# A change to a kernel

A Trainium2 kernel in Tile. Each change is traced through the code before it is run; then its result is given, and at the end why.

## The inputs

From the reference program:

~~~python
D_MODEL = 1024
BATCH = 1
SEQ = 256
DEPTH = 1
CHUNK = 64
EPS = 1e-6
ROPE_THETA = 10000.0
A_HEADS = 8
A_DK = 64
A_DV = 64
CONV_K = 4
B_HEADS = 8
B_KV_HEADS = 2
B_HD = 64
IDX_HEADS = 8
IDX_HD = 64
TOPK_MAX = 256
N_GROUPS = 4
EXPERTS_PER_GROUP = 4
N_EXPERTS = N_GROUPS * EXPERTS_PER_GROUP
TOPK_IN_GROUP = 2
D_EXPERT = 256
A_QK_W = A_HEADS * A_DK
A_V_W = A_HEADS * A_DV
B_Q_W = B_HEADS * B_HD
B_KV_W = B_KV_HEADS * B_HD
CONV_W = 2 * A_QK_W + A_V_W
IN_SPLITS = (
    ("a_q", A_QK_W), ("a_k", A_QK_W), ("a_v", A_V_W), ("a_z", A_V_W),
    ("a_beta", A_HEADS), ("a_alpha", A_HEADS),
    ("b_q", B_Q_W), ("b_k", B_KV_W), ("b_v", B_KV_W),
    ("i_q", IDX_HEADS * IDX_HD), ("i_k", IDX_HD), ("i_w", IDX_HEADS),
    ("gate_a", D_MODEL), ("gate_b", D_MODEL),
)
D_IN = sum(n for _, n in IN_SPLITS)
PLE_DIM = 256
HG_HEADS = 4
HG_DK = 128
HG_DV = 128
HG_KW = HG_HEADS * HG_DK
HG_VW = HG_HEADS * HG_DV
HG_CHUNK = 64
FOX_HEADS = 8
FOX_DH = 64
FOX_BLOCK = 128
def setup_inputs(seed=0):
    out = dict(first_inputs(seed))
    for name, value in second_inputs(seed + 1).items():
        if name != "x":
            out[name + "_2"] = value
    return out
def setup_inputs(seed=0):
    import zlib
    import numpy as np
    out = dict(_drawn_inputs(seed))
    spreads = {}
    factors = {'b_gate': 7.952,
     'a_norm_g': 3.815,
     'norm2_g': 2.89,
     'b_router_expert': 4.98,
     'norm_mix_g_2': 5.257,
     'hg_lb_logits_2': 8.0,
     'hg_onorm_g_2': 8.0,
     'fox_q_norm_g_2': 8.0,
     'fox_k_norm_g_2': 8.0,
     'norm_ffn_g_2': 15.409,
     'norm_ple_g_2': 200.0,
     'w_ple_gate_2': 23.808,
     'p_2': 8.0,
     'w_ple_proj_2': 8.0}
    for name, (base, spread) in spreads.items():
        noise = np.random.default_rng([zlib.crc32(name.encode()), seed]).standard_normal(out[name].shape)
        drawn = base * np.exp(spread * noise) if base else spread * noise
        out[name] = jnp.asarray(drawn.astype(out[name].dtype))
    for name, factor in factors.items():
        out[name] = (out[name] * factor).astype(out[name].dtype)
    return out
~~~

## The kernel

This version passes the check below. Parts that the changes do not touch are left out, as marked.

~~~python
from contextlib import ExitStack
import numpy as np
import concourse.bass as bass
import concourse.tile as tile
from concourse import mybir
from concourse._compat import with_exitstack
F32 = mybir.dt.float32
F32R = mybir.dt.float32r
I32 = mybir.dt.int32
AF = mybir.ActivationFunctionType
ALU = mybir.AluOpType
AX = mybir.AxisListType
PSUM = bass.MemoryType.PSUM
S = 256
D = 1024
EPS = 1e-6
NEG = -1e30
CAP = 64
NE = 16
DFF = 2816
RAW = 1024
def _constants():
    p = np.arange(128)
    c = {}
    same = (p[:, None] // 64) == (p[None, :] // 64)
# ... lines 26 to 32 left out
    j = np.arange(64)
    pm = p % 64
    c["inc"] = pm[:, None] <= j[None, :]
    c["str"] = pm[:, None] < j[None, :]
    c["mb"] = (pm[:, None] // 16) == np.arange(4)[None, :]
    c["xm"] = (p[:, None] % 32) // 16 == np.arange(2)[None, :]
    c["eye16"] = np.broadcast_to(np.eye(16).reshape(1, 256), (128, 256))
    for s in (16, 32):
        c[f"m{s}"] = ((pm[:, None] // (2 * s)) == (j[None, :] // (2 * s))) & (
            pm[:, None] % (2 * s) >= s) & (j[None, :] % (2 * s) < s)
    for s in (32, 16, 8, 4, 2, 1):
        c[f"h{s}"] = ((p[:, None] // (2 * s)) == (p[None, :] // (2 * s))) & (
# ... lines 45 to 55 left out
    return off, np.ascontiguousarray(np.concatenate(arrs, axis=1))
COFF, CST = _constants()
@with_exitstack
def body(ctx, tc, I, out, dbg=None):
    nc = tc.nc
    V, A, G, T, SY = nc.vector, nc.scalar, nc.gpsimd, nc.tensor, nc.sync
    dbg = dbg or {}
    cpool = ctx.enter_context(tc.tile_pool(name="cpool", bufs=1))
    wp = ctx.enter_context(tc.tile_pool(name="wp", bufs=3))
    bp = ctx.enter_context(tc.tile_pool(name="bp", bufs=18))
    sp = ctx.enter_context(tc.tile_pool(name="sp", bufs=6))
    psa = ctx.enter_context(tc.tile_pool(name="psa", bufs=4, space=PSUM))
    pss = ctx.enter_context(tc.tile_pool(name="pss", bufs=4, space=PSUM))
    cnt = [0]
    def nm(s):
        cnt[0] += 1
        return f"{s}{cnt[0]}"
    def b4(shape, dt=F32, n="b"):
        return bp.tile(shape, dt, tag="b4", name=nm(n), bufs=17)
    def b2(shape, dt=F32, n="c"):
        return sp.tile(shape, dt, tag="b2", name=nm(n), bufs=16)
    def b1(shape, dt=F32, n="d"):
        return sp.tile(shape, dt, tag="b1", name=nm(n), bufs=4)
    def tiny(shape, dt=F32, n="t"):
        n_el = int(np.prod(shape[1:]))
        tag, bufs = ("t16", 48) if n_el <= 16 else ("t64", 14) if n_el <= 64 else ("t128", 2)
        return sp.tile(shape, dt, tag=tag, name=nm(n), bufs=bufs)
    def weave(*gens):
        live = [[0, n, g] for g, n in gens]
        while live:
            e = min(live, key=lambda e: e[0] / e[1])
            e[0] += 1
            if next(e[2], StopIteration) is StopIteration:
                live.remove(e)
    def drain(g):
        for _ in g:
            pass
    def acc():
        return psa.tile([128, 512], F32, tag="acc", name=nm("acc"))
    def sm():
        return pss.tile([128, 512], F32, tag="sm", name=nm("sm"))
    def show(name, ap, sl=None):
        if name in dbg:
            d = dbg[name]
            SY.dma_start(d if sl is None else d[sl], ap)
    def bcast_row(ap, n, off=0):
        return bass.AP(tensor=ap.tensor, offset=ap.offset + off, ap=[[0, 128], [1, n]])
    xt = [b4([128, D], n="x") for _ in range(2)]
    for t in range(2):
        SY.dma_start(xt[t], I["x"][0, t * 128:(t + 1) * 128, :])
    cst = cpool.tile([128, CST.shape[1]], F32, name="cst")
    A.dma_start(cst, I["cst"])
    def C(k):
        o, n = COFF[k]
        return cst[:, o:o + n]
    ident = C("ident")
    prow = cpool.tile([74, 128], F32, name="prow")
# ... lines 113 to 120 left out
    bct = cpool.tile([128, sum(n for _, n in bcw)], F32, name="bct")
# ... lines 122 to 126 left out
    posi = cpool.tile([128, 2], I["positions"].dtype, name="posi")
    with nc.allow_non_contiguous_dma(reason="256 positions"):
        G.dma_start(posi, I["positions"][0].rearrange("(a p) -> p a", p=128))
    parps = sm()
    T.transpose(parps[:, 0:74], prow, ident[0:74, 0:74])
    par = cpool.tile([128, 74], F32, name="par")
    V.tensor_copy(par, parps[:, 0:74])
    hbg = cpool.tile([128, 16], F32, name="hbg")
    V.tensor_scalar(hbg, par[:, 0:16], 0.5, None, op0=ALU.mult)
    def rsqrt(v, shape):
        y = tiny(shape, n="ry")
        a = tiny(shape, n="ra")
        h = tiny(shape, n="rh")
        yi = tiny(shape, I32, n="ri")
        V.tensor_scalar(yi, v.bitcast(I32), 1, None, op0=ALU.logical_shift_right)
# ... lines 142 to 144 left out
        for _ in range(3):
# ... lines 146 to 151 left out
        return y
    def rms(x, g):
        gb = b4([128, D], n="g")
        SY.dma_start(gb, bcast_row(g, D))
        res = []
        for t in range(2):
            y = b4([128, D], n="y")
            ss = tiny([128, 1])
            A.activation(y, x[t], AF.Square, accum_out=ss)
            v = tiny([128, 1])
            V.tensor_scalar(v, ss, 1.0 / D, EPS, op0=ALU.mult, op1=ALU.add)
            r = rsqrt(v, [128, 1])
            V.scalar_tensor_tensor(y, x[t], r, gb, op0=ALU.mult, op1=ALU.mult)
            res.append(y)
        return res
    class HT:
        def __init__(self, nb):
            self.n = nb
            self.h = [b4([128, 4, S], F32R, n="hh") for _ in range(-(-nb // 4))]
            self.l = [b4([128, 4, S], F32R, n="hl") for _ in range(-(-nb // 4))]
        def hi(self, k, a=0, b=S):
            return self.h[k // 4][:, k % 4, a:b]
        def lo(self, k, a=0, b=S):
            return self.l[k // 4][:, k % 4, a:b]
    def split_psum(ps, hi, lo):
        A.activation(hi, ps, AF.Copy)
        V.tensor_tensor(lo, ps, hi.bitcast(F32), op=ALU.subtract)
    def transpose_in(y, nb=8, ht=None):
        ht = ht or HT(nb)
        for t in range(2):
            for j in range(-(-nb // 4)):
                ps = sm()
                n = min(4, nb - 4 * j)
                for k in range(n):
                    T.transpose(ps[:, k * 128:(k + 1) * 128], y[t][:, (4 * j + k) * 128:(4 * j + k + 1) * 128], ident)
                p3 = ps[:, :n * 128].rearrange("p (k t) -> p k t", k=n)
                split_psum(p3, ht.h[j][:, :n, t * 128:(t + 1) * 128], ht.l[j][:, :n, t * 128:(t + 1) * 128])
        return ht
    def wsplit(raw, n):
        hi = wp.tile([128, RAW], F32R, tag="whi", name=nm("whi"), bufs=4)
        lo = wp.tile([128, RAW], F32R, tag="wlo", name=nm("wlo"), bufs=4)
        A.activation(hi[:, :n], raw[:, :n], AF.Copy)
        V.tensor_tensor(lo[:, :n], raw[:, :n], hi[:, :n].bitcast(F32), op=ALU.subtract)
        return hi, lo
    def wload(src, a, n):
        raw = wp.tile([128, RAW], F32, tag="raw", name=nm("raw"), bufs=8)
        SY.dma_start(raw[:, :a * n].rearrange("p (a n) -> p a n", a=a), src)
        hi, lo = wsplit(raw, a * n)
        return (hi[:, :a * n].rearrange("p (a n) -> p a n", a=a),
                lo[:, :a * n].rearrange("p (a n) -> p a n", a=a))
    def kchunks(K, n):
        st = RAW // n
        return [(k0, min(st, K - k0)) for k0 in range(0, K, st)]
    def tm(ht, w, c0, n, emit):
        K = w.shape[0] // 128
        ps = [acc(), acc()]
# ... lines 208 to 218 left out
    def fm(ht, w, c0, nb, emit):
        K = w.shape[0] // 128
        ps = [acc() for _ in range(nb)]
# ... lines 222 to 230 left out
        for f in range(nb):
            emit(f, ps[f][:, :S])
    def softplus(o, x, shape):
        a = tiny(shape)
        V.scalar_tensor_tensor(a, x, -1.0, x, op0=ALU.mult, op1=ALU.max)
        e = tiny(shape)
        A.activation(e, a, AF.Exp, scale=-1.0)
        d = tiny(shape)
        V.tensor_scalar(d, e, 2.0, None, op0=ALU.add)
# ... lines 240 to 242 left out
        V.tensor_tensor(z, e, r, op=ALU.mult)
        z2 = tiny(shape)
        V.tensor_tensor(z2, z, z, op=ALU.mult)
# ... lines 246 to 250 left out
        V.tensor_tensor(q, q, z, op=ALU.mult)
        V.scalar_tensor_tensor(o, x, 0.0, q, op0=ALU.max, op1=ALU.add)
    def to_ht(o):
        return transpose_in(o, 4)
    def finish_mix(w, c_gate, bias, hT):
        gates = []
        for br in range(2):
            sg = [bp.tile([128, 4, S], F32, tag="sg", name=nm("sg"), bufs=4) for _ in range(2)]
            for hf in range(2):
                def em(f, ps, hf=hf, br=br, sg=sg):
                    blk = hf * 4 + f
                    bb = bias[:, br * 8 + blk:br * 8 + blk + 1] if bias is not None else 0.0
                    A.activation(sg[hf][:, f], ps, AF.Tanh, bias=bb, scale=0.5)
                fm(hT, w, c_gate + br * 1024 + hf * 512, 4, em)
            gates.append(sg)
        return gates
    def merge(gates, hA, hB, wa, wb):
        for br, (h, w) in enumerate(((hA, wa), (hB, wb))):
            for hf in range(2):
                def em(f, ps, hf=hf, br=br):
                    g = gates[br][hf][:, f]
                    V.scalar_tensor_tensor(g, g, 1.0, ps, op0=ALU.add, op1=ALU.mult)
                fm(h, w, hf * 512, 4, em)
        ht = HT(8)
        for hf in range(2):
# ... lines 276 to 280 left out
    def out_proj(ht, w, x):
        for hf in range(2):
            def em(t, ps, hf=hf):
                c = slice(hf * 512, (hf + 1) * 512)
                V.tensor_tensor(x[t][:, c], x[t][:, c], ps, op=ALU.add)
            tm(ht, w, hf * 512, 512, em)
# ... lines 287 to 290 left out
    def z_group(a, b):
        def em(t, ps):
            if a < 784:
                A.activation(zB[t][:, a:b], ps, AF.Copy)
            else:
                A.activation(zI[t][:, a - 784:b - 784], ps, AF.Copy)
        tm(hT, w_in, 2048 + a, b - a, em)
    z_group(0, 512)
    qkvT = [b4([128, 4, S], n="qkvT") for _ in range(3)]
    for i in (1, 0, 2):
        def em(f, ps, i=i):
            zc = sp.tile([128, S + 3], F32, tag="zc", name=nm("zc"), bufs=2)
            G.memset(zc[:, 0:3], 0.0)
            A.activation(zc[:, 3:], ps, AF.Copy)
            y = b1([128, S], n="cy")
            cw = [par[:, 16 + j * 12 + i * 4 + f:17 + j * 12 + i * 4 + f] for j in range(4)]
            V.tensor_scalar(y, ps, cw[3], None, op0=ALU.mult)
            for j in (2, 1, 0):
                V.scalar_tensor_tensor(y, zc[:, j:j + S], cw[j], y, op0=ALU.mult, op1=ALU.add)
            th = b1([128, S], n="ct")
            A.activation(th, y, AF.Tanh, scale=0.5)
            V.scalar_tensor_tensor(qkvT[i][:, f], th, 1.0, y, op0=ALU.add, op1=ALU.mult)
# ... lines 313 to 331 left out
    PI = 3.1415925
    wr = tiny([128, 2, 32])
    def wrap(r):
        V.tensor_scalar(wr, r, PI, -2.0 * np.pi, op0=ALU.is_gt, op1=ALU.mult)
        V.tensor_tensor(r, r, wr, op=ALU.add)
        V.tensor_scalar(r, r, -PI, PI, op0=ALU.max, op1=ALU.min)
# ... lines 338 to 341 left out
    rcos = cpool.tile([128, 2, 2, 32], F32, name="rcos")
    rsin = cpool.tile([128, 2, 2, 32], F32, name="rsin")
# ... lines 344 to 347 left out
    def rope(t, z, nh):
        aa = b4([128, nh, 2, 32], n="ra")
        bb = b4([128, nh, 2, 32], n="rb")
        z4 = z.rearrange("p h (s d) -> p h s d", s=2)
        V.tensor_tensor(aa, z4, rcos[:, t][:, None].to_broadcast([128, nh, 2, 32]), op=ALU.mult)
        for s in range(2):
            G.tensor_tensor(bb[:, :, s], z4[:, :, 1 - s], rsin[:, t, s][:, None].to_broadcast([128, nh, 32]), op=ALU.mult)
        return aa, bb
    oB = []
    def dsa():
# ... lines 358 to 428 left out
        for t in range(2):
# ... lines 430 to 433 left out
            for b in range(0, 4, 2):
# ... lines 435 to 440 left out
                for a_ in range(2):
                    L = b2([128, 2, S], n="L")
# ... lines 443 to 469 left out
    def hv(ap):
        return ap.rearrange("p (b q) -> p q b", q=2)
    oA, oeps = [], []
    def delta():
# ... lines 474 to 487 left out
        LT = b4([128, 2, 2, 4, 64], n="LT")
        QK = b4([128, 2, 2, 4, 64], n="QK")
        eG = b4([128, 4, S], n="eG")
        for t in range(2):
# ... lines 492 to 520 left out
            R = b2([128, 2, 4, 64], n="R")
# ... lines 522 to 567 left out
        V.tensor_tensor(kG, kT, eG, op=ALU.mult)
        qG = b4([128, 4, S], n="qG")
        V.tensor_tensor(qG, qT, eG, op=ALU.mult)
        def quads(ap, o):
            V.transpose(o, ap)
        mb, xm = C("mb"), C("xm")
        M = b4([128, 16, 4, 16], n="M")
# ... lines 575 to 593 left out
        DD = b4([128, 2, 8, 64], n="DD")
        DT = b4([128, 2, 8, 64], n="DT")
        for dst, src in ((DT, Ti), (DD, Ti.rearrange("p i j -> p j i"))):
            Z = b2([128, 16, 2, 16], n="Z")
            V.tensor_tensor(Z, src[:, :, None].to_broadcast([128, 16, 2, 16]),
                            xm[:, None, :, None].to_broadcast([128, 16, 2, 16]), op=ALU.mult)
            Y = b2([128, 16, 2, 16], n="Y")
# ... lines 601 to 606 left out
        for s in (16, 32):
            for t in range(2):
                lt = LT[:, t].rearrange("p q b i -> p (q b) i")
                def prod(lh, rh):
                    ps = sm()
                    p3 = ps.rearrange("p (h i) -> p h i", h=8)
                    for h in range(8):
                        for c in range(2):
                            r = slice(c * 64, c * 64 + 64)
                            T.matmul(p3[r, h], lh[r, h], rh[r, h], start=True, stop=True)
                    return p3
                px = prod(lt, DD[:, t])
                X = b2([128, 8, 64], n="X")
# ... lines 620 to 679 left out
    def em(t, ps):
        th = b2([128, 512], n="zth")
        A.activation(th, ps, AF.Tanh, scale=0.5)
        V.scalar_tensor_tensor(sz[t], th, 1.0, ps, op0=ALU.add, op1=ALU.mult)
        hg = tiny([128, 64])
        V.tensor_scalar(hg, bco["a_norm_g"], 0.5, None, op0=ALU.mult)
        z3 = sz[t].rearrange("p (h d) -> p h d", d=64)
        V.tensor_tensor(z3, z3, hg[:, None].to_broadcast([128, 8, 64]), op=ALU.mult)
# ... lines 688 to 695 left out
        V.tensor_reduce(ss, sq, axis=AX.X, op=ALU.add)
# ... lines 697 to 700 left out
        on = b2([128, 512], n="on")
# ... lines 702 to 707 left out
    xt = [b4([128, D], n="x") for _ in range(2)]
    for t in range(2):
        SY.dma_start(xt[t], I["x"][0, t * 128:(t + 1) * 128, :])
    out_proj(mT, I["w_out"][0], xt)
    for t in range(2):
        show("x1", xt[t], slice(t * 128, (t + 1) * 128))
    hn = rms(xt, I["norm2_g"])
    wr20 = cpool.tile([128, 8, 20], F32, name="wr20")
    G.dma_start(wr20[:, :, 0:4], I["w_router_group"][0].rearrange("(k p) c -> p k c", p=128))
    G.dma_start(wr20[:, :, 4:20], I["w_router_expert"][0].rearrange("(k p) c -> p k c", p=128))
    lg = acc()
    for t in range(2):
        for j in range(2):
            ps = sm()
            for k in range(4):
                T.transpose(ps[:, k * 128:(k + 1) * 128], hn[t][:, (4 * j + k) * 128:(4 * j + k + 1) * 128], ident)
            hs = b2([128, 4, 128], n="hs")
            A.activation(hs.rearrange("p k t -> p (k t)"), ps, AF.Copy)
            for k in range(4):
                T.matmul(lg[0:20, t * 128:(t + 1) * 128], wr20[:, 4 * j + k], hs[:, k], start=j == 0 and k == 0, stop=j == 1 and k == 3)
    lgs = b1([20, S], n="lgs")
    A.activation(lgs, lg[0:20, :S], AF.Copy)
    lt_ = sm()
    for t in range(2):
        T.transpose(lt_[:, t * 20:(t + 1) * 20], lgs[:, t * 128:(t + 1) * 128], ident[0:20, 0:20])
    rl = tiny([128, 2, 20])
    brt = bass.AP(tensor=bco["b_router_group"].tensor, offset=bco["b_router_group"].offset,
                  ap=[bco["b_router_group"].ap[0], [0, 2], [1, 20]])
    V.tensor_tensor(rl, lt_[:, 0:40].rearrange("p (t c) -> p t c", t=2), brt, op=ALU.add)
    four = C("four")[:, None].to_broadcast([128, 2, 4])
    def top1(x):
        m = tiny([128, 2])
        V.tensor_reduce(m, x, axis=AX.X, op=ALU.max)
        e = tiny([128, 2, 4])
        V.tensor_tensor(e, x, m[:, :, None].to_broadcast([128, 2, 4]), op=ALU.is_equal)
        V.tensor_tensor(e, e, four, op=ALU.mult)
        f = tiny([128, 2])
        V.tensor_reduce(f, e, axis=AX.X, op=ALU.max)
        V.tensor_tensor(e, e, f[:, :, None].to_broadcast([128, 2, 4]), op=ALU.is_equal)
        return m, e
    def bc4(m):
        return m[:, :, None].to_broadcast([128, 2, 4])
    gm, goh = top1(rl[:, :, 0:4])
    ge = tiny([128, 2, 4])
    V.tensor_tensor(ge, rl[:, :, 0:4], bc4(gm), op=ALU.subtract)
    A.activation(ge, ge, AF.Exp)
    gsum = tiny([128, 2])
    V.tensor_reduce(gsum, ge, axis=AX.X, op=ALU.add)
    ggate = tiny([128, 2])
    V.reciprocal(ggate, gsum)
    el = tiny([128, 2, 4, 4])
    el4 = rl[:, :, 4:20].rearrange("p t (g e) -> p t g e", g=4)
    for t in range(2):
        V.tensor_tensor(el[:, t], el4[:, t], goh[:, t, :, None].to_broadcast([128, 4, 4]), op=ALU.mult)
# ... lines 762 to 764 left out
    V.tensor_reduce(em_, eg, axis=AX.X, op=ALU.max)
    V.tensor_tensor(eg, eg, bc4(em_), op=ALU.subtract)
    A.activation(eg, eg, AF.Exp)
    es = tiny([128, 2])
    V.tensor_reduce(es, eg, axis=AX.X, op=ALU.add)
    V.reciprocal(es, es)
    V.tensor_tensor(eg, eg, bc4(es), op=ALU.mult)
    p1_, oh1 = top1(eg)
    ep2 = tiny([128, 2, 4])
    V.scalar_tensor_tensor(ep2, oh1, -4.0, eg, op0=ALU.mult, op1=ALU.add)
    p2_, oh2 = top1(ep2)
    den = tiny([128, 2])
    V.tensor_tensor(den, p1_, p2_, op=ALU.add)
    V.reciprocal(den, den)
    V.tensor_tensor(den, den, ggate, op=ALU.mult)
    wts = tiny([128, 2, 2])
    V.tensor_tensor(wts[:, 0], p1_, den, op=ALU.mult)
    V.tensor_tensor(wts[:, 1], p2_, den, op=ALU.mult)
    sel = tiny([128, 2, 2, 16])
    for i, oh in enumerate((oh1, oh2)):
        for t in range(2):
            V.tensor_tensor(sel[:, i, t].rearrange("p (g e) -> p g e", g=4), goh[:, t, :, None].to_broadcast([128, 4, 4]),
                            oh[:, t, None].to_broadcast([128, 4, 4]), op=ALU.mult)
    both = tiny([128, 2, 16])
    V.tensor_tensor(both, sel[:, 0], sel[:, 1], op=ALU.add)
    pp = sm()
    for t in range(2):
        T.matmul(pp[:, t * 16:(t + 1) * 16], C("su128"), both[:, t], start=True, stop=t == 0)
        if t:
            T.matmul(pp[:, 16:32], C("ones"), both[:, 0], start=False, stop=True)
    T.matmul(pp[:, 32:48], C("ones"), both[:, 0], start=True, stop=False)
    T.matmul(pp[:, 32:48], C("ones"), both[:, 1], start=False, stop=True)
    pos = cpool.tile([128, 2, 16], F32, name="pos")
    V.tensor_copy(pos, pp[:, 0:32].rearrange("p (t e) -> p t e", t=2))
    maxc = tiny([128, 1])
    V.tensor_reduce(maxc, pp[:, 32:48], axis=AX.X, op=ALU.max)
    maxi = cpool.tile([128, 1], I32, name="maxi")
    V.tensor_copy(maxi, maxc)
    fits = tiny([128, 2, 16])
    V.tensor_scalar(fits, pos, float(CAP), None, op0=ALU.is_lt)
    psel = tiny([128, 2, 16])
    V.scalar_tensor_tensor(psel, pos, 1.0, both, op0=ALU.add, op1=ALU.mult)
    V.tensor_tensor(psel, psel, fits, op=ALU.mult)
    V.tensor_scalar(psel, psel, -1.0, None, op0=ALU.add)
    comb = cpool.tile([128, 2, 16], F32, name="comb")
    sid = cpool.tile([128, 2, 2], I32, name="sid")
    wfit = cpool.tile([128, 2, 2], F32, name="wfit")
    slot = tiny([128, 2, 16])
    V.tensor_tensor(slot, pos, C("e64")[:, None].to_broadcast([128, 2, 16]), op=ALU.add)
    V.tensor_tensor(slot, slot, fits, op=ALU.mult)
    tmp = tiny([128, 2, 16])
# ... lines 816 to 823 left out
    V.tensor_tensor(wfit, wts, fi, op=ALU.mult)
# ... lines 825 to 834 left out
    V.tensor_tensor(comb, comb, nof, op=ALU.mult)
    hnh = [b4([128, 8, 128], F32R, n="hnh") for _ in range(2)]
    hnl = [b4([128, 8, 128], F32R, n="hnl") for _ in range(2)]
    for t in range(2):
        src = hn[t].rearrange("s (p k) -> s k p", k=8)
        A.activation(hnh[t], src, AF.Copy)
        V.tensor_tensor(hnl[t], src, hnh[t].bitcast(F32), op=ALU.subtract)
    ydr = tc.dram_tile([NE * CAP, D], F32, name="ydr")
    for g in range(4):
        oh = b4([128, 2, 4, 64], F32R, n="oh")
        for t in range(2):
            V.tensor_tensor(oh[:, t], C("iota")[:, None].to_broadcast([128, 4, 64]),
                            psel[:, t, 4 * g:4 * g + 4][:, :, None].to_broadcast([128, 4, 64]), op=ALU.is_equal)
        xg = [b4([128, 8, 2, 64], F32R, n="xg") for _ in range(4)]
        for k in range(8):
            ps = sm()
            for i, src in enumerate((hnh, hnl)):
                for t in range(2):
                    T.matmul(ps[:, i * 256:(i + 1) * 256], src[t][:, k], oh[:, t].rearrange("p e s -> p (e s)"),
                             start=t == 0, stop=t == 1)
            p4 = ps.rearrange("p (i e s) -> p i e s", i=2, e=4)
            for e in range(4):
                if e % 2:
                    V.tensor_copy(xg[e][:, k], p4[:, :, e])
                else:
                    A.activation(xg[e][:, k], p4[:, :, e], AF.Copy)
        for e in range(4):
            ex = 4 * g + e
            ph = acc()
            for j in range(4):
                raw = wp.tile([128, RAW], F32, tag="raw", name=nm("raw"), bufs=8)
                r4 = raw.rearrange("p (i k f) -> p i k f", i=2, k=2)
                for i, w in enumerate(("w_exp_gate", "w_exp_up")):
                    SY.dma_start(r4[:, i], I[w][0, ex].rearrange("(p k) f -> p k f", k=8)[:, 2 * j:2 * j + 2])
                hi, lo = wsplit(raw, RAW)
                for k in range(2):
                    for w in (hi, lo):
                        T.matmul(ph, xg[e][:, 2 * j + k].rearrange("p i s -> p (i s)"),
                                 w.rearrange("p (i k f) -> p i k f", i=2, k=2)[:, :, k],
                                 start=j == 0 and k == 0 and w is hi, stop=j == 3 and k == 1 and w is lo)
            tl = b2([64, 512], n="tl")
            A.activation(tl, ph[64:128], AF.Copy)
            h13 = b2([64, 512], n="h13")
            V.tensor_tensor(h13, ph[0:64], tl, op=ALU.add)
            sl = b2([64, 256], n="sl")
            A.activation(sl, h13[:, 0:256], AF.Silu)
            G.tensor_tensor(sl, sl, h13[:, 256:512], op=ALU.mult)
            pa = sm()
            for k in range(2):
                T.transpose(pa[:, k * 64:(k + 1) * 64], sl.rearrange("s (p k) -> s k p", k=2)[:, k], ident[0:64, 0:64])
            aT = b1([128, 2, 2, 64], F32R, n="aT")
            pa3 = pa[:, :128].rearrange("p (k s) -> p k s", k=2)
            split_psum(pa3, aT[:, :, 0], aT[:, :, 1])
            yo = b4([64, D], n="yo")
            pys = [acc(), acc()]
            for k in range(2):
                raw = wp.tile([128, RAW], F32, tag="raw", name=nm("raw"), bufs=8)
                SY.dma_start(raw, I["w_exp_down"][0, ex].rearrange("(p k) d -> p k d", k=2)[:, k])
                hi, lo = wsplit(raw, RAW)
                for hf in range(2):
                    for w in (hi, lo):
                        T.matmul(pys[hf], aT[:, k].rearrange("p i s -> p (i s)"), w[:, hf * 512:(hf + 1) * 512],
                                 start=k == 0 and w is hi, stop=k == 1 and w is lo)
            for hf in range(2):
                py = pys[hf]
                c = slice(hf * 512, (hf + 1) * 512)
                yl = b2([64, 512], n="yl")
                A.activation(yl, py[64:128], AF.Copy)
                V.tensor_tensor(yo[:, c], py[0:64], yl, op=ALU.add)
            SY.dma_start(ydr[ex * CAP:(ex + 1) * CAP, :], yo)
    most = nc.values_load(maxi[0:1, 0:1], min_val=0, max_val=S)
    with tc.If(most > CAP):
        hx = rms(xt, I["norm2_g"])
        hxT = [b4([128, 4, S], n="hxT") for _ in range(2)]
        for t in range(2):
            for j in range(2):
                ps = sm()
                for k in range(4):
                    T.transpose(ps[:, k * 128:(k + 1) * 128], hx[t][:, (4 * j + k) * 128:(4 * j + k + 1) * 128], ident)
                V.tensor_copy(hxT[j][:, :, t * 128:(t + 1) * 128], ps.rearrange("p (k t) -> p k t", k=4))
        for ex in range(NE):
            hh = []
            for w in ("w_exp_gate", "w_exp_up"):
                pf = [acc(), acc()]
                for j in range(2):
                    raw = wp.tile([128, RAW], F32, tag="raw", name=nm("raw"), bufs=8)
                    r3 = raw.rearrange("p (k f) -> p k f", k=4)
                    SY.dma_start(r3, I[w][0, ex, j * 512:(j + 1) * 512, :].rearrange("(k p) f -> p k f", p=128))
                    for f in range(2):
                        for k in range(4):
# ... lines 925 to 928 left out
            for f in range(2):
                A.activation(ax[:, f], hh[0][f][:, :S], AF.Silu)
                V.tensor_tensor(ax[:, f], ax[:, f], hh[1][f][:, :S], op=ALU.mult)
            rd = []
            for f in range(2):
                raw = wp.tile([128, RAW], F32, tag="raw", name=nm("raw"), bufs=8)
                SY.dma_start(raw, I["w_exp_down"][0, ex, f * 128:(f + 1) * 128, :])
                rd.append(raw)
            for t in range(2):
                for hf in range(2):
                    c = slice(hf * 512, (hf + 1) * 512)
                    py = acc()
                    for f in range(2):
                        T.matmul(py, ax[:, f, t * 128:(t + 1) * 128], rd[f][:, c], start=f == 0, stop=f == 1)
                    V.scalar_tensor_tensor(xt[t][:, c], py, comb[:, t, ex:ex + 1], xt[t][:, c], op0=ALU.mult, op1=ALU.add)
    for t in range(2):
        for i in range(2):
            yg = b4([128, D], n="yg")
            G.indirect_dma_start(out=yg, out_offset=None, in_=ydr,
                                 in_offset=bass.IndirectOffsetOnAxis(ap=sid[:, i, t:t + 1], axis=0))
            V.scalar_tensor_tensor(xt[t], yg, wfit[:, i, t:t + 1], xt[t], op0=ALU.mult, op1=ALU.add)
    for t in range(2):
# ... lines 951 to 961 left out
        def em(t, ps, j=j):
            a, b = j * 386, (j + 1) * 386
            q = zq[t].rearrange("p h d -> p (h d)")
            if b <= 1024:
                A.activation(q[:, a:b], ps, AF.Copy)
            elif a >= 1024:
                A.activation(zv[t][:, a - 1024:b - 1024], ps, AF.Copy)
            else:
                A.activation(q[:, a:1024], ps[:, :1024 - a], AF.Copy)
                A.activation(zv[t][:, 0:b - 1024], ps[:, 1024 - a:], AF.Copy)
# ... lines 972 to 1008 left out
        V.tensor_reduce(ss, sq, axis=AX.X, op=ALU.add)
# ... lines 1010 to 1014 left out
        for dst, j, gain in ((fqT, 0, gq), (fkT, 1, par[:, 73:74])):
# ... lines 1016 to 1020 left out
    for t in range(2):
# ... lines 1022 to 1025 left out
        for b in range(0, 4, 2):
# ... lines 1027 to 1032 left out
            for a_ in range(2):
                L = b2([128, 2, S], n="L")
# ... lines 1035 to 1070 left out
    V.tensor_tensor(mx, l0, l1, op=ALU.max)
    e0 = tiny([128, 4])
    e1 = tiny([128, 4])
    V.tensor_tensor(e0, l0, mx, op=ALU.subtract)
    V.tensor_tensor(e1, l1, mx, op=ALU.subtract)
    A.activation(e0, e0, AF.Exp)
    A.activation(e1, e1, AF.Exp)
    V.tensor_tensor(e1, e1, e0, op=ALU.add)
    V.reciprocal(e1, e1)
    V.tensor_tensor(e0, e0, e1, op=ALU.mult)
    V.tensor_scalar(lb1, e0, -0.5, 0.5, op0=ALU.mult, op1=ALU.add)
    V.tensor_tensor(lb2, e0, lb1, op=ALU.add)
# ... lines 1083 to 1086 left out
    def em(f, ps):
        th = b1([128, S], n="qth")
        A.activation(th, ps, AF.Tanh, scale=0.5)
        V.scalar_tensor_tensor(qT[:, f], th, 1.0, ps, op0=ALU.add, op1=ALU.mult)
    fm(hT, w2, 0, 4, em)
    fg = b4([128, 4, S], n="fg")
    def em(f, ps):
        th = b1([128, S], n="fth")
        A.activation(th, ps, AF.Tanh, scale=0.5)
        V.tensor_scalar(fg[:, f], th, lb1[:, f:f + 1], lb2[:, f:f + 1], op0=ALU.mult, op1=ALU.add)
        V.tensor_scalar(kT[:, f], th, nlb1[:, f:f + 1], olb2[:, f:f + 1], op0=ALU.mult, op1=ALU.add)
# ... lines 1098 to 1107 left out
    def em(t, ps):
        A.activation(hv_[t], ps, AF.Copy)
    tm(hT, w2, 1024, 512, em)
    def em(t, ps):
        th = b2([128, 512], n="gth")
        A.activation(th, ps, AF.Tanh, scale=0.5)
        V.scalar_tensor_tensor(hg[t], th, 1.0, ps, op0=ALU.add, op1=ALU.mult)
        og = tiny([128, 128])
        V.tensor_scalar(og, bco["hg_onorm_g_2"], 0.5, None, op0=ALU.mult)
        g3 = hg[t].rearrange("p (h d) -> p h d", d=128)
        V.tensor_tensor(g3, g3, og[:, None].to_broadcast([128, 4, 128]), op=ALU.mult)
# ... lines 1119 to 1137 left out
    SF = b2([128, 4, 128], n="SF")
    ps = sm()
# ... lines 1140 to 1142 left out
    ST = [b2([128, 4, 128], n="ST") for _ in range(2)]
    for t in range(2):
        ps = sm()
# ... lines 1146 to 1148 left out
        V.tensor_scalar(hid, ident, 0.5, None, op0=ALU.mult)
        V.tensor_tensor(ST[t], ps.rearrange("p (h t) -> p h t", h=4), hid[:, None].to_broadcast([128, 4, 128]), op=ALU.mult)
    W = b4([128, 4, S], n="W")
# ... lines 1152 to 1160 left out
        ps = sm()
# ... lines 1162 to 1164 left out
    for s in (32, 16, 8, 4, 2, 1):
# ... lines 1166 to 1171 left out
        W = b4([128, 4, S], n="W")
# ... lines 1173 to 1194 left out
        V.tensor_reduce(ss, sq, axis=AX.X, op=ALU.add)
# ... lines 1196 to 1211 left out
    aT = HT(22)
# ... lines 1213 to 1216 left out
        def em(f, ps):
            A.activation(gs[:, f], ps, AF.Silu)
        fm(hT, wg, g * 512, nb, em)
        def em(f, ps):
            V.tensor_tensor(ac[:, f], gs[:, f], ps, op=ALU.mult)
# ... lines 1222 to 1232 left out
    for hf in range(2):
        sgs = [b2([128, 512], n="sgs") for _ in range(2)]
        def em(t, ps):
            A.activation(sgs[t], ps, AF.Tanh, scale=0.5)
        tm(hP, I["w_ple_gate_2"][0], hf * 512, 512, em)
        def em(t, ps, hf=hf):
            c = slice(hf * 512, (hf + 1) * 512)
            V.scalar_tensor_tensor(sgs[t], sgs[t], 1.0, ps, op0=ALU.add, op1=ALU.mult)
            V.scalar_tensor_tensor(x2[t][:, c], sgs[t], 0.5, x2[t][:, c], op0=ALU.mult, op1=ALU.add)
            SY.dma_start(out[0, t * 128:(t + 1) * 128, c], x2[t][:, c])
        tm(pH, I["w_ple_proj_2"][0], hf * 512, 512, em)
_INS = ['x', 'positions', 'norm1_g', 'w_in', 'b_gate', 'conv_w', 'a_log', 'dt_bias', 'a_norm_g', 'w_proj_a', 'w_proj_b',
# ... lines 1245 to 1248 left out
def kernel(**inputs):
# ... lines 1250 to 1252 left out
    arrays, I = {}, {}
    for name in _INS:
        a = np.ascontiguousarray(inputs[name])
        arrays[f"in_{name}"] = a
        I[name] = nc.dram_tensor(f"in_{name}", a.shape, mybir.dt.from_np(a.dtype), kind="ExternalInput").ap()
    arrays["in_cst"] = CST
    I["cst"] = nc.dram_tensor("in_cst", CST.shape, F32, kind="ExternalInput").ap()
    out = nc.dram_tensor("out_0", (1, S, D), F32, kind="ExternalOutput").ap()
# ... lines 1261 to 1265 left out
~~~

## The check

Each version is built for the chip and then run in the instruction-level simulator with its race detector on. The run must end, and the outputs must be finite and agree with the reference within bounds. A version can fail by a data race, a semaphore race, a deadlock, NaN or inf, wrong values, a read of memory that it has not written, or a refusal by the build. The simulator fills memory that was never written with NaN and refuses most reads of bytes that still belong to an earlier tile. Tile gives a tile its slot at its first write; tiles of one tag take their slots in the order in which the code first writes them, while other ready work may be reordered; a deadlock over slots is found when the kernel is built.

## Change 1, to the kernel above

~~~diff
--- before.py
+++ after.py
@@ -34,6 +34,7 @@
     pm = p % 64
     c["inc"] = pm[:, None] <= j[None, :]
     c["str"] = pm[:, None] < j[None, :]
+    c["i64"] = pm[:, None] == j[None, :]
     c["mb"] = (pm[:, None] // 16) == np.arange(4)[None, :]
     c["xm"] = (p[:, None] % 32) // 16 == np.arange(2)[None, :]
     c["eye16"] = np.broadcast_to(np.eye(16).reshape(1, 256), (128, 256))
@@ -78,7 +79,7 @@
         return sp.tile(shape, dt, tag="b1", name=nm(n), bufs=4)
     def tiny(shape, dt=F32, n="t"):
         n_el = int(np.prod(shape[1:]))
-        tag, bufs = ("t16", 48) if n_el <= 16 else ("t64", 14) if n_el <= 64 else ("t128", 2)
+        tag, bufs = ("t16", 48) if n_el <= 16 else ("t64", 10) if n_el <= 64 else ("t128", 6)
         return sp.tile(shape, dt, tag=tag, name=nm(n), bufs=bufs)
     def weave(*gens):
         live = [[0, n, g] for g, n in gens]
@@ -127,6 +128,9 @@
     posi = cpool.tile([128, 2], I["positions"].dtype, name="posi")
     with nc.allow_non_contiguous_dma(reason="256 positions"):
         G.dma_start(posi, I["positions"][0].rearrange("(a p) -> p a", p=128))
+    wr20 = cpool.tile([128, 8, 20], F32, name="wr20")
+    G.dma_start(wr20[:, :, 0:4], I["w_router_group"][0].rearrange("(k p) c -> p k c", p=128))
+    G.dma_start(wr20[:, :, 4:20], I["w_router_expert"][0].rearrange("(k p) c -> p k c", p=128))
     parps = sm()
     T.transpose(parps[:, 0:74], prow, ident[0:74, 0:74])
     par = cpool.tile([128, 74], F32, name="par")
@@ -711,11 +715,19 @@
     out_proj(mT, I["w_out"][0], xt)
     for t in range(2):
         show("x1", xt[t], slice(t * 128, (t + 1) * 128))
+    def up_raw(ex, j):
+        raw = wp.tile([128, RAW], F32, tag="raw", name=nm("raw"), bufs=8)
+        r4 = raw.rearrange("p (i k f) -> p i k f", i=2, k=2)
+        for i, w in enumerate(("w_exp_gate", "w_exp_up")):
+            SY.dma_start(r4[:, i], I[w][0, ex].rearrange("(p k) f -> p k f", k=8)[:, 2 * j:2 * j + 2])
+        return raw
     hn = rms(xt, I["norm2_g"])
-    wr20 = cpool.tile([128, 8, 20], F32, name="wr20")
-    G.dma_start(wr20[:, :, 0:4], I["w_router_group"][0].rearrange("(k p) c -> p k c", p=128))
-    G.dma_start(wr20[:, :, 4:20], I["w_router_expert"][0].rearrange("(k p) c -> p k c", p=128))
-    lg = acc()
+    first = {}
+    for ex, j in ((0, 0), (0, 1), (0, 2), (0, 3), (1, 0), (1, 1), (1, 2), (1, 3)):
+        first[ex, j] = up_raw(ex, j)
+    for j in range(4):
+        first[0, j] = wsplit(first[0, j], RAW)
+    lg = sm()
     for t in range(2):
         for j in range(2):
             ps = sm()
@@ -724,37 +736,25 @@
             hs = b2([128, 4, 128], n="hs")
             A.activation(hs.rearrange("p k t -> p (k t)"), ps, AF.Copy)
             for k in range(4):
-                T.matmul(lg[0:20, t * 128:(t + 1) * 128], wr20[:, 4 * j + k], hs[:, k], start=j == 0 and k == 0, stop=j == 1 and k == 3)
-    lgs = b1([20, S], n="lgs")
-    A.activation(lgs, lg[0:20, :S], AF.Copy)
-    lt_ = sm()
-    for t in range(2):
-        T.transpose(lt_[:, t * 20:(t + 1) * 20], lgs[:, t * 128:(t + 1) * 128], ident[0:20, 0:20])
+                T.matmul(lg[:, t * 20:(t + 1) * 20], hs[:, k], wr20[:, 4 * j + k], start=j == 0 and k == 0, stop=j == 1 and k == 3)
     rl = tiny([128, 2, 20])
     brt = bass.AP(tensor=bco["b_router_group"].tensor, offset=bco["b_router_group"].offset,
                   ap=[bco["b_router_group"].ap[0], [0, 2], [1, 20]])
-    V.tensor_tensor(rl, lt_[:, 0:40].rearrange("p (t c) -> p t c", t=2), brt, op=ALU.add)
+    V.tensor_tensor(rl, lg[:, 0:40].rearrange("p (t c) -> p t c", t=2), brt, op=ALU.add)
     four = C("four")[:, None].to_broadcast([128, 2, 4])
+    def bc4(m):
+        return m[:, :, None].to_broadcast([128, 2, 4])
     def top1(x):
         m = tiny([128, 2])
         V.tensor_reduce(m, x, axis=AX.X, op=ALU.max)
         e = tiny([128, 2, 4])
-        V.tensor_tensor(e, x, m[:, :, None].to_broadcast([128, 2, 4]), op=ALU.is_equal)
+        V.tensor_tensor(e, x, bc4(m), op=ALU.is_equal)
         V.tensor_tensor(e, e, four, op=ALU.mult)
         f = tiny([128, 2])
         V.tensor_reduce(f, e, axis=AX.X, op=ALU.max)
-        V.tensor_tensor(e, e, f[:, :, None].to_broadcast([128, 2, 4]), op=ALU.is_equal)
+        V.tensor_tensor(e, e, bc4(f), op=ALU.is_equal)
         return m, e
-    def bc4(m):
-        return m[:, :, None].to_broadcast([128, 2, 4])
     gm, goh = top1(rl[:, :, 0:4])
-    ge = tiny([128, 2, 4])
-    V.tensor_tensor(ge, rl[:, :, 0:4], bc4(gm), op=ALU.subtract)
-    A.activation(ge, ge, AF.Exp)
-    gsum = tiny([128, 2])
-    V.tensor_reduce(gsum, ge, axis=AX.X, op=ALU.add)
-    ggate = tiny([128, 2])
-    V.reciprocal(ggate, gsum)
     el = tiny([128, 2, 4, 4])
     el4 = rl[:, :, 4:20].rearrange("p t (g e) -> p t g e", g=4)
     for t in range(2):
@@ -773,13 +773,6 @@
     ep2 = tiny([128, 2, 4])
     V.scalar_tensor_tensor(ep2, oh1, -4.0, eg, op0=ALU.mult, op1=ALU.add)
     p2_, oh2 = top1(ep2)
-    den = tiny([128, 2])
-    V.tensor_tensor(den, p1_, p2_, op=ALU.add)
-    V.reciprocal(den, den)
-    V.tensor_tensor(den, den, ggate, op=ALU.mult)
-    wts = tiny([128, 2, 2])
-    V.tensor_tensor(wts[:, 0], p1_, den, op=ALU.mult)
-    V.tensor_tensor(wts[:, 1], p2_, den, op=ALU.mult)
     sel = tiny([128, 2, 2, 16])
     for i, oh in enumerate((oh1, oh2)):
         for t in range(2):
@@ -794,18 +787,38 @@
             T.matmul(pp[:, 16:32], C("ones"), both[:, 0], start=False, stop=True)
     T.matmul(pp[:, 32:48], C("ones"), both[:, 0], start=True, stop=False)
     T.matmul(pp[:, 32:48], C("ones"), both[:, 1], start=False, stop=True)
-    pos = cpool.tile([128, 2, 16], F32, name="pos")
-    V.tensor_copy(pos, pp[:, 0:32].rearrange("p (t e) -> p t e", t=2))
     maxc = tiny([128, 1])
     V.tensor_reduce(maxc, pp[:, 32:48], axis=AX.X, op=ALU.max)
     maxi = cpool.tile([128, 1], I32, name="maxi")
     V.tensor_copy(maxi, maxc)
+    pos = cpool.tile([128, 2, 16], F32, name="pos")
+    V.tensor_copy(pos, pp[:, 0:32].rearrange("p (t e) -> p t e", t=2))
     fits = tiny([128, 2, 16])
     V.tensor_scalar(fits, pos, float(CAP), None, op0=ALU.is_lt)
-    psel = tiny([128, 2, 16])
+    psel = cpool.tile([128, 2, 16], F32, name="psel")
     V.scalar_tensor_tensor(psel, pos, 1.0, both, op0=ALU.add, op1=ALU.mult)
     V.tensor_tensor(psel, psel, fits, op=ALU.mult)
     V.tensor_scalar(psel, psel, -1.0, None, op0=ALU.add)
+    hnh = [b4([128, 8, 128], F32R, n="hnh") for _ in range(2)]
+    hnl = [b4([128, 8, 128], F32R, n="hnl") for _ in range(2)]
+    for t in range(2):
+        src = hn[t].rearrange("s (p k) -> s k p", k=8)
+        A.activation(hnh[t], src, AF.Copy)
+        V.tensor_tensor(hnl[t], src, hnh[t].bitcast(F32), op=ALU.subtract)
+    ge = tiny([128, 2, 4])
+    V.tensor_tensor(ge, rl[:, :, 0:4], bc4(gm), op=ALU.subtract)
+    A.activation(ge, ge, AF.Exp)
+    gsum = tiny([128, 2])
+    V.tensor_reduce(gsum, ge, axis=AX.X, op=ALU.add)
+    ggate = tiny([128, 2])
+    V.reciprocal(ggate, gsum)
+    den = tiny([128, 2])
+    V.tensor_tensor(den, p1_, p2_, op=ALU.add)
+    V.reciprocal(den, den)
+    V.tensor_tensor(den, den, ggate, op=ALU.mult)
+    wts = tiny([128, 2, 2])
+    V.tensor_tensor(wts[:, 0], p1_, den, op=ALU.mult)
+    V.tensor_tensor(wts[:, 1], p2_, den, op=ALU.mult)
     comb = cpool.tile([128, 2, 16], F32, name="comb")
     sid = cpool.tile([128, 2, 2], I32, name="sid")
     wfit = cpool.tile([128, 2, 2], F32, name="wfit")
@@ -833,91 +846,21 @@
     nof = tiny([128, 2, 16])
     V.tensor_scalar(nof, fits, -1.0, 1.0, op0=ALU.mult, op1=ALU.add)
     V.tensor_tensor(comb, comb, nof, op=ALU.mult)
-    hnh = [b4([128, 8, 128], F32R, n="hnh") for _ in range(2)]
-    hnl = [b4([128, 8, 128], F32R, n="hnl") for _ in range(2)]
-    for t in range(2):
-        src = hn[t].rearrange("s (p k) -> s k p", k=8)
-        A.activation(hnh[t], src, AF.Copy)
-        V.tensor_tensor(hnl[t], src, hnh[t].bitcast(F32), op=ALU.subtract)
-    ydr = tc.dram_tile([NE * CAP, D], F32, name="ydr")
-    for g in range(4):
-        oh = b4([128, 2, 4, 64], F32R, n="oh")
-        for t in range(2):
-            V.tensor_tensor(oh[:, t], C("iota")[:, None].to_broadcast([128, 4, 64]),
-                            psel[:, t, 4 * g:4 * g + 4][:, :, None].to_broadcast([128, 4, 64]), op=ALU.is_equal)
-        xg = [b4([128, 8, 2, 64], F32R, n="xg") for _ in range(4)]
-        for k in range(8):
-            ps = sm()
-            for i, src in enumerate((hnh, hnl)):
-                for t in range(2):
-                    T.matmul(ps[:, i * 256:(i + 1) * 256], src[t][:, k], oh[:, t].rearrange("p e s -> p (e s)"),
-                             start=t == 0, stop=t == 1)
-            p4 = ps.rearrange("p (i e s) -> p i e s", i=2, e=4)
-            for e in range(4):
-                if e % 2:
-                    V.tensor_copy(xg[e][:, k], p4[:, :, e])
-                else:
-                    A.activation(xg[e][:, k], p4[:, :, e], AF.Copy)
-        for e in range(4):
-            ex = 4 * g + e
-            ph = acc()
-            for j in range(4):
-                raw = wp.tile([128, RAW], F32, tag="raw", name=nm("raw"), bufs=8)
-                r4 = raw.rearrange("p (i k f) -> p i k f", i=2, k=2)
-                for i, w in enumerate(("w_exp_gate", "w_exp_up")):
-                    SY.dma_start(r4[:, i], I[w][0, ex].rearrange("(p k) f -> p k f", k=8)[:, 2 * j:2 * j + 2])
-                hi, lo = wsplit(raw, RAW)
-                for k in range(2):
-                    for w in (hi, lo):
-                        T.matmul(ph, xg[e][:, 2 * j + k].rearrange("p i s -> p (i s)"),
-                                 w.rearrange("p (i k f) -> p i k f", i=2, k=2)[:, :, k],
-                                 start=j == 0 and k == 0 and w is hi, stop=j == 3 and k == 1 and w is lo)
-            tl = b2([64, 512], n="tl")
-            A.activation(tl, ph[64:128], AF.Copy)
-            h13 = b2([64, 512], n="h13")
-            V.tensor_tensor(h13, ph[0:64], tl, op=ALU.add)
-            sl = b2([64, 256], n="sl")
-            A.activation(sl, h13[:, 0:256], AF.Silu)
-            G.tensor_tensor(sl, sl, h13[:, 256:512], op=ALU.mult)
-            pa = sm()
-            for k in range(2):
-                T.transpose(pa[:, k * 64:(k + 1) * 64], sl.rearrange("s (p k) -> s k p", k=2)[:, k], ident[0:64, 0:64])
-            aT = b1([128, 2, 2, 64], F32R, n="aT")
-            pa3 = pa[:, :128].rearrange("p (k s) -> p k s", k=2)
-            split_psum(pa3, aT[:, :, 0], aT[:, :, 1])
-            yo = b4([64, D], n="yo")
-            pys = [acc(), acc()]
-            for k in range(2):
-                raw = wp.tile([128, RAW], F32, tag="raw", name=nm("raw"), bufs=8)
-                SY.dma_start(raw, I["w_exp_down"][0, ex].rearrange("(p k) d -> p k d", k=2)[:, k])
-                hi, lo = wsplit(raw, RAW)
-                for hf in range(2):
-                    for w in (hi, lo):
-                        T.matmul(pys[hf], aT[:, k].rearrange("p i s -> p (i s)"), w[:, hf * 512:(hf + 1) * 512],
-                                 start=k == 0 and w is hi, stop=k == 1 and w is lo)
-            for hf in range(2):
-                py = pys[hf]
-                c = slice(hf * 512, (hf + 1) * 512)
-                yl = b2([64, 512], n="yl")
-                A.activation(yl, py[64:128], AF.Copy)
-                V.tensor_tensor(yo[:, c], py[0:64], yl, op=ALU.add)
-            SY.dma_start(ydr[ex * CAP:(ex + 1) * CAP, :], yo)
     most = nc.values_load(maxi[0:1, 0:1], min_val=0, max_val=S)
     with tc.If(most > CAP):
-        hx = rms(xt, I["norm2_g"])
         hxT = [b4([128, 4, S], n="hxT") for _ in range(2)]
         for t in range(2):
             for j in range(2):
                 ps = sm()
                 for k in range(4):
-                    T.transpose(ps[:, k * 128:(k + 1) * 128], hx[t][:, (4 * j + k) * 128:(4 * j + k + 1) * 128], ident)
+                    T.transpose(ps[:, k * 128:(k + 1) * 128], hn[t][:, (4 * j + k) * 128:(4 * j + k + 1) * 128], ident)
                 V.tensor_copy(hxT[j][:, :, t * 128:(t + 1) * 128], ps.rearrange("p (k t) -> p k t", k=4))
         for ex in range(NE):
             hh = []
             for w in ("w_exp_gate", "w_exp_up"):
                 pf = [acc(), acc()]
                 for j in range(2):
-                    raw = wp.tile([128, RAW], F32, tag="raw", name=nm("raw"), bufs=8)
+                    raw = b4([128, RAW], n="fraw")
                     r3 = raw.rearrange("p (k f) -> p k f", k=4)
                     SY.dma_start(r3, I[w][0, ex, j * 512:(j + 1) * 512, :].rearrange("(k p) f -> p k f", p=128))
                     for f in range(2):
@@ -931,7 +874,7 @@
                 V.tensor_tensor(ax[:, f], ax[:, f], hh[1][f][:, :S], op=ALU.mult)
             rd = []
             for f in range(2):
-                raw = wp.tile([128, RAW], F32, tag="raw", name=nm("raw"), bufs=8)
+                raw = b4([128, RAW], n="fraw")
                 SY.dma_start(raw, I["w_exp_down"][0, ex, f * 128:(f + 1) * 128, :])
                 rd.append(raw)
             for t in range(2):
@@ -941,6 +884,69 @@
                     for f in range(2):
                         T.matmul(py, ax[:, f, t * 128:(t + 1) * 128], rd[f][:, c], start=f == 0, stop=f == 1)
                     V.scalar_tensor_tensor(xt[t][:, c], py, comb[:, t, ex:ex + 1], xt[t][:, c], op0=ALU.mult, op1=ALU.add)
+    ydr = tc.dram_tile([NE * CAP, D], F32, name="ydr")
+    xgs = {}
+    def gather(g):
+        oh = b4([128, 2, 4, 64], F32R, n="oh")
+        for t in range(2):
+            V.tensor_tensor(oh[:, t], C("iota")[:, None].to_broadcast([128, 4, 64]),
+                            psel[:, t, 4 * g:4 * g + 4][:, :, None].to_broadcast([128, 4, 64]), op=ALU.is_equal)
+        xg = [b4([128, 2, 4, 2, 64], F32R, n="xg") for _ in range(4)]
+        for k in range(8):
+            ps = sm()
+            p4 = ps.rearrange("p (e i s) -> p e i s", e=4, i=2)
+            for i, src in enumerate((hnh, hnl)):
+                for t in range(2):
+                    T.matmul(p4[:, :, i], src[t][:, k], oh[:, t], start=t == 0, stop=t == 1)
+            dst = xg[k // 2][:, k % 2].rearrange("p e i s -> p (e i s)")
+            if k % 2:
+                V.tensor_copy(dst, ps)
+            else:
+                A.activation(dst, ps, AF.Copy)
+        xgs[g] = xg
+    def up(ex):
+        g, e = divmod(ex, 4)
+        ph = acc()
+        for j in range(4):
+            hi, lo = first.pop((ex, j), None) if ex == 0 else wsplit(first.pop((ex, j), None) or up_raw(ex, j), RAW)
+            for k in range(2):
+                for w in (hi, lo):
+                    T.matmul(ph, xgs[g][j][:, k, e].rearrange("p i s -> p (i s)"),
+                             w.rearrange("p (i k f) -> p i k f", i=2, k=2)[:, :, k],
+                             start=j == 0 and k == 0 and w is hi, stop=j == 3 and k == 1 and w is lo)
+        return ph
+    def act(ph):
+        hs = b2([128, 512], n="hs")
+        A.activation(hs, ph, AF.Copy)
+        pa = sm()
+        for b in range(4):
+            T.matmul(pa[:, b * 64:(b + 1) * 64], hs[:, b * 128:(b + 1) * 128], C("i64"), start=True, stop=True)
+        sl = tiny([128, 128])
+        A.activation(sl, pa[:, 0:128], AF.Silu)
+        aT = tiny([128, 2, 64])
+        V.tensor_tensor(aT.rearrange("p k s -> p (k s)"), sl, pa[:, 128:256], op=ALU.mult)
+        return aT
+    def down(ex, aT):
+        yo = b4([64, D], n="yo")
+        pys = [acc(), acc()]
+        for k in range(2):
+            raw = wp.tile([128, RAW], F32, tag="raw", name=nm("raw"), bufs=8)
+            SY.dma_start(raw, I["w_exp_down"][0, ex, k * 128:(k + 1) * 128, :])
+            for hf in range(2):
+                T.matmul(pys[hf][0:64], aT[:, k], raw[:, hf * 512:(hf + 1) * 512], start=k == 0, stop=k == 1)
+        A.activation(yo[:, 0:512], pys[0][0:64], AF.Copy)
+        V.tensor_copy(yo[:, 512:1024], pys[1][0:64])
+        SY.dma_start(ydr[ex * CAP:(ex + 1) * CAP, :], yo)
+    gather(0)
+    prev = None
+    for ex in range(NE):
+        ph = up(ex)
+        if prev is not None:
+            down(ex - 1, prev)
+        prev = act(ph)
+        if ex % 4 == 2 and ex < 12:
+            gather(ex // 4 + 1)
+    down(NE - 1, prev)
     for t in range(2):
         for i in range(2):
             yg = b4([128, D], n="yg")
~~~

### Trace

1. Hunks in order.
- `c["i64"]`: new 128×64 constant, 1 where `p % 64 == j`; `cst` grows by 256 B per partition.
- `tiny`: tag t64 goes 14→10 slots, t128 goes 2→6.
- The `wr20` loads move to the start.
- `up_raw` and `first`: 8 `raw` tiles loaded early, 4 split into `whi`/`wlo`; `lg` moves from `acc` to `sm`.
- The router matmul swaps operands; `lgs` and `lt_` are removed; `bc4` moves up.
- `ge`/`ggate` and `den`/`wts` move later; `psel` goes to `cpool`; `hnh`/`hnl` move earlier.
- The expert loop moves behind `tc.If`; the If reads `hn` and takes its weights from `b4`.
- New `gather`, `up`, `act`, `down`, and a pipelined loop.

2. Router. `hs[:, k]` is [128 d, 128 tokens] as lhsT and `wr20[:, 4*j+k]` is [128 d, 20], so the output is [128 tokens, 20]. Both map d as `(k p)`. Group t=0 fills columns 0:20 with 8 matmuls, then the t=1 start clears the bank's bits. The Trainium skill, "PSUM — Partial Sum Buffer", states that this clears bits and not data, so columns 0:20 survive. `lg` holds one of 4 `sm` slots and the four `ps` tiles pass through the other 3. `rl` reads columns 0:40, all written.

3. Do the prefetched tiles block a slot across the If? `first` takes raw 8 of 8, whi 4 of 4 and wlo 4 of 4. The four `wsplit` calls release the raw tiles of expert 0. The raw tiles of expert 1 and all whi/wlo tiles stay live until `up(0)` and `up(1)`. Between them, `rms` uses `b4`, and the printed If lines use `b4([128, RAW], n="fraw")`, `acc` and `sm`. Lines 925 to 928 are left out; `ax` is created there. No printed line asks for raw, whi or wlo in that span.

4. Count of `b4` (17 slots) in the If, taking `ax`, whose tag is left out, as `b4` too: xt 2, hn 2, hnh/hnl 4, hxT 2 make 10, plus `ax` and at least one `fraw`, or two for `rd`. That is about 13. The `gates` use tag sg. The old If also held `hx` and `gb`, which are gone. `xt` is not changed between `hn = rms(...)` and the If, so `hn` equals the old `hx`. After the If: xt 2, hnh/hnl 4, xg 4 + 4, oh 1, yo 1 make 16, under 17.

5. Count of t64 (17 to 64 elements, 10 slots). Order: `rl` (40), `el` (32), `sel` (64), `both`, `fits`, `slot`, `tmp`, `nof` (32 each). `psel` has left the tag. `rl` now lives until `ge`, and by then at most `rl`, `sel`, `both`, `fits` must be live. Later `sel`, `fits`, `slot`, `tmp`, `nof` give 5. Lines 816 to 823, lines 825 to 834 and the t64 users in `delta` are left out, so the peak elsewhere cannot be formed. The printed peak is 5 of 10. The t16 tag keeps `gm`, `p1_`, `p2_` longer, which is a handful of 48.

6. Space. t64 loses 4×256 B = 1024 B and t128 gains 4×512 B = 2048 B. `cst` gains 256 B and `psel` 128 B. Net growth is about 1.4 KiB. The printed pools give wp 16×4 KiB = 64 KiB, b4 68 KiB, sg 16 KiB, b2 32 KiB, b1 4 KiB, zc 2×1056 B, t16 3 KiB, t64 2.5 KiB, t128 3 KiB, about 194.6 KiB. The size of `cst` and `bct` depends on omitted lines, so the margin to about 208 KiB cannot be summed. This remains an open risk.

7. `gather`. `p4[:, :, i]` addresses columns e·128 + i·64 + s, four runs of 64, and `oh[:, t]` supplies 256 columns in (e, s) order. For i=0: t=0 starts, t=1 adds. For i=1: the t=0 start clears the bank's bits and writes its own columns, and t=1 adds there. The i=0 group is already complete, and the Trainium skill, "TensorE: Matmul & The Clock Gate", states that matmuls start and end in program order. All 512 columns are written before the copy. k=0 goes to `xg[0][:, 0]`, k=5 to `xg[2][:, 1]`, k=7 to `xg[3][:, 1]`. Whether a float32r matmul may take a strided output, the Trainium skill does not say; the runs are unit-step, even and aligned. `dst` is an F32R tile written by the same two copy forms as before.

8. `up`. `xgs[g][j][:, k, e]` holds chunk 2j+k, and the weights load `[:, 2*j:2*j+2]` of the same `(p k)` split, so the contraction matches. For ex=0 `first.pop` returns the (hi, lo) pair. For ex=1 it returns a tile, and `tile or up_raw(...)` takes its truth value; a non-empty tile is expected to be true. For ex≥2 `None` leads to `up_raw`. `gather(1)` runs at ex=2, `gather(2)` at ex=6, `gather(3)` at ex=10, each before `up(4)`, `up(8)`, `up(12)`.

9. Slots in the loop. `acc`: `ph(ex)` plus two `pys` make 3. Does `ph(ex-1)` block? It is released by the copy in `act`, issued before `up(ex)`, so the peak is 4 of 4 at worst and drains. `raw` order is up(1) from the prefetch, down(0) ×2, up(2) ×4, down(1) ×2, and each is consumed in code order. `wsplit` for ex=1 needs whi slots freed by the matmuls of `up(0)`, which need only `gather(0)`. t128 holds `sl` and two `aT`, 3 of 6. No cycle forms.

10. `act`. Rows of `ph` are (i, s): 0:64 hi, 64:128 lo. Columns are gate 0:256 and up 256:512. `hs[:, b*128:(b+1)*128]` as lhsT against `C("i64")` gives out[f, s] = hs[s, f] + hs[64+s, f], which is the old `h13` transposed. b=0,1 fill columns 0:128 with the gate as (k, s), and b=2,3 fill 128:256 with the up part in the same order. `sl * pa[:, 128:256]` has one PSUM input. `aT[p, k, s]` is feature k·128+p. The omitted tail of `_constants` packs the dict; `inc` and `str` have the same boolean 128×64 form.

11. `down`. The load is now `[k*128:(k+1)*128, :]`, so partition p is feature k·128+p, matching `aT`. Both operands are F32. The output `pys[hf][0:64]` is 64×512, one bank, with start at k=0. The two evacuations read different banks and write disjoint halves of `yo`. ex=0 writes `ydr` rows 0:64 and `down(15)` writes 960:1024, so every row is written before the indirect read. Empty slots gather zeros and give finite zeros.

12. Moved scalars. `ggate`, `den`, `wts` are written before `wfit = wts * fi`. `maxc` and `pos` both read `pp` on VectorE after the last matmul. The fallback adds to `xt` before the gathered sum, as it did before.

13. Weighing. No printed line gives a fault that is certain. The possible ones rank as a build refusal (space, strided float32r output), then a slot deadlock from t64 at 10 or from tiles held across the If. The riskiest new access is `T.matmul(p4[:, :, i], ...)`, closed by `start=t == 0, stop=t == 1` with i as the outer loop. The version is expected to pass.

Verdict before the run: it passes the check (chance of passing: 66 in 100).

### Result

The version deadlocked.

~~~text
DeadlockException: Deadlock detected!
Tile whi951_4664 (needed by I-4666, InstActivation from kernel.py::197) is waiting for a slot of tag 'whi' of pool 'wp' (bufs=4); all of that tag's slots are held by whi635_3257, whi637_3261, whi639_3265, whi641_3269.
Tile raw975_4744 (needed by I-4745, InstDMACopy from kernel.py::722) is waiting for a slot of tag 'raw' of pool 'wp' (bufs=8); all of that tag's slots are held by raw631_3245, raw632_3248, raw633_3251, raw634_3254, raw962_4699, raw963_4703, raw969_4722, raw972_4733.
Tile hxT686_3447 (needed by I-3446, BassTileConditionalBlock from kernel.py::850) is waiting for a slot of tag 'b4' of pool 'bp' (bufs=17); only 8 of that tag's slots are held (by hnh672_3384, hnh673_3385, hnl674_3386, hnl675_3387, x582_3037, x583_3038, y613_3195, y620_3214), but this control-flow block can't start until as many are free as its body uses.
If the tiles on a line above must be live at the same time, raise bufs= for their tag or give some of them another tag.
  line 1267, in kernel: with tile.TileContext(nc) as tc:
~~~

## Trying a fix

The third line is the root: the If waits for `b4`. Its eight holders are `xt` (x582, x583), `hn` (y613, y620), `hnh` and `hnl`; nine of 17 slots are free. The body names two `hxT` and, per expert, four plus two `fraw`: 98 tiles over 16 experts. The block reserves its use before starting, likely well beyond step 4's in-order count. `gather(0)` comes later in `b4`, so `up(0)` cannot free whi635 to whi641; whi951 then cannot split raw631, and raw975 waits. The change's two `n="fraw"` lines set it off. The weights need slots free throughout the If. Tag raw would not do: expert 1's prefetch holds four of eight. Tag sg has four 4 KiB slots, idle once `merge` has consumed the gates.

~~~diff
--- before.py
+++ after.py
@@ -861,5 +861,5 @@
                 pf = [acc(), acc()]
                 for j in range(2):
-                    raw = b4([128, RAW], n="fraw")
+                    raw = bp.tile([128, RAW], F32, tag="sg", name=nm("fraw"), bufs=4)
                     r3 = raw.rearrange("p (k f) -> p k f", k=4)
                     SY.dma_start(r3, I[w][0, ex, j * 512:(j + 1) * 512, :].rearrange("(k p) f -> p k f", p=128))
@@ -875,5 +875,5 @@
             rd = []
             for f in range(2):
-                raw = b4([128, RAW], n="fraw")
+                raw = bp.tile([128, RAW], F32, tag="sg", name=nm("fraw"), bufs=4)
                 SY.dma_start(raw, I["w_exp_down"][0, ex, f * 128:(f + 1) * 128, :])
                 rd.append(raw)
~~~

The body's printed `b4` demand falls to two `hxT` against nine free slots, and sg offers four slots where `rd` holds two at once. No space is added, since an sg tile is already 4 KiB. The risks are `ax`, whose tag is left out and which is likely `b2`, and a fault in the pipelined loop or in the numbers that the deadlock hid. The loop's printed counts fit, which favours a pass. Chance of passing: 77 in 100.

The patched version passed the check.

The patch cures the deadlock; it was not run on a chip. The pass shows that the two `fraw` lines made the block's demand on `b4` too large. That sg is idle by then rested in part on left-out lines, 276 to 280 at the end of `merge`; the pass bears it out. Inside the If at most four `fraw` tiles can now be held at once; the prefetch and the pipelined loop stay.

## Why change 1 failed

The deciding rule comes from the message: a control-flow block starts only once its body's slots are free, tag by tag. The message does not state a cap at a tag's `bufs`, but the body's 96 weight tiles passed in tag `raw` of 8 slots before the change and in tag sg of 4 slots after the patch. Before the change only `xt` was live in `b4` across the If among the printed tiles. The printed body took 5 `b4` tiles, and its weights used tag `raw`, then empty.

On a chip. The build stops while the instructions are being ordered, so no program exists and nothing reaches a chip.

The trace in hindsight. Step 4 went wrong: "plus `ax` and at least one `fraw`, or two for `rd`. That is about 13." The sum can stand as a peak of live tiles, though the tag of `ax` is not printed. It assumed without checking that a `tc.If` can start without its body's slots being free, as straight code can.

Step 9 is false in "No cycle forms": it ends the chain at `gather(0)` and does not ask what `gather(0)` itself waits for.

Step 3 is false in "Between them, `rms` uses `b4`": `hn = rms(xt, I["norm2_g"])` stands before the prefetch, and the call inside the If is removed. This has no part in the deadlock.

Step 13 is false in "No printed line gives a fault that is certain": the two printed `fraw` lines give it. It listed "tiles held across the If" only as a lesser risk. Its other risks (space, the strided float32r output, t64 at 10) and the prefetch of step 3 all stand in the patched version, which passed the check.

To carry over. When a change moves a `tc.If`, adds or retags tiles inside it, or keeps more tiles live across it, compare for each tag the number of tiles that the whole unrolled body creates, capped at the tag's `bufs` (the patched version's 96 `fraw` tiles in a tag of 4 slots passed), with the slots left free by tiles live across the block: if it is no larger, the block finds its slots free, which the peak of live tiles does not show.
